# A change to a kernel

A Trainium2 kernel in Tile. Each change is traced through the code before it is run; then its result is given, and at the end why.

## The inputs

From the reference program:

~~~python
D_MODEL = 1024
BATCH = 1
SEQ = 2048
DEPTH = 1
HEAD_DIM = 64
D_MIX = D_MODEL
D_CONV = D_MIX // 2
D_ATTN = D_MIX - D_CONV
N_HEADS = D_ATTN // HEAD_DIM
CONV_WIDTH = 3
DILATED_BRANCHES = ((128, 1), (512, 4), (2048, 16))
BLOCK = 128
D_FF = ((-(-8 * D_MODEL // 3) + 255) // 256) * 256
D_IN = 3 * D_CONV + 3 * D_ATTN
EPS = 1e-6
kernel_name = "hybrid_shortconv_dilated_swa_swiglu"
_drawn_inputs = setup_inputs
def setup_inputs(seed: int = 0) -> dict:
    key = jax.random.key(seed)
    ks = jax.random.split(key, 13)
    f32 = jnp.float32
    def gain(k_, n):
        return 1.0 + 0.05 * jax.random.normal(k_, (DEPTH, n), f32)
    return {
        "x": jax.random.normal(ks[0], (BATCH, SEQ, D_MODEL), f32),
        "g_mix": gain(ks[1], D_MODEL),
        "w_in": jax.random.normal(ks[2], (DEPTH, D_MODEL, D_IN), f32) * D_MODEL ** -0.5,
        "conv_w": jax.random.normal(ks[3], (DEPTH, CONV_WIDTH, D_CONV), f32) * CONV_WIDTH ** -0.5,
        "g_q": gain(ks[4], HEAD_DIM),
        "g_k": gain(ks[5], HEAD_DIM),
        "g_conv_out": gain(ks[6], D_CONV),
        "g_attn_out": gain(ks[7], D_ATTN),
        "w_out": jax.random.normal(ks[8], (DEPTH, D_MIX, D_MODEL), f32) * D_MIX ** -0.5,
        "g_ffn": gain(ks[9], D_MODEL),
        "w_gate": jax.random.normal(ks[10], (DEPTH, D_MODEL, D_FF), f32) * D_MODEL ** -0.5,
        "w_up": jax.random.normal(ks[11], (DEPTH, D_MODEL, D_FF), f32) * D_MODEL ** -0.5,
        "w_down": jax.random.normal(ks[12], (DEPTH, D_FF, D_MODEL), f32) * D_FF ** -0.5,
    }
def setup_inputs(seed=0):
    import zlib
    import numpy as np
    out = dict(_drawn_inputs(seed))
    spreads = {}
    factors = {}
    for name, (base, spread) in spreads.items():
        noise = np.random.default_rng([zlib.crc32(name.encode()), seed]).standard_normal(out[name].shape)
        drawn = base * np.exp(spread * noise) if base else spread * noise
        out[name] = __import__('jax').numpy.asarray(drawn.astype(out[name].dtype))
    for name, factor in factors.items():
        out[name] = (out[name] * factor).astype(out[name].dtype)
    return out
~~~

## The kernel

This version passes the check below. Parts that the changes do not touch are left out, as marked.

~~~python
from contextlib import ExitStack, nullcontext
from itertools import chain, islice
import math
import concourse.bass as bass
import concourse.tile as tile
from concourse import mybir
from concourse.masks import make_identity
F32 = mybir.dt.float32
F16 = mybir.dt.float16
I32 = mybir.dt.int32
AF = mybir.ActivationFunctionType
ALU = mybir.AluOpType
AX = mybir.AxisListType
PSUM = bass.MemoryType.PSUM
DRAM = bass.MemoryType.DRAM
P = 128
S = 2048
D = 1024
KC = D // P
NT = S // P
# ... lines 21 to 23 left out
HD = 64
EPS = 1e-6
class Builder:
# ... lines 27 to 87 left out
    def gains(self, pool, parts, tag, shift):
# ... lines 89 to 91 left out
        for ap in parts:
            n = ap.shape[0] // P
# ... lines 94 to 98 left out
    def weights(self, cols, ux, dst=None, raw=None):
        nc = self.nc
        C = sum(ap.shape[1] for ap in cols)
# ... lines 102 to 104 left out
        for ap in cols:
            n = ap.shape[1]
# ... lines 107 to 116 left out
        sg = self.wsm.tile([P, KC], F32, name="w_sg")
        nc.vector.tensor_scalar_mul(sg, self.g_in[0], s)
        for k in range(KC):
            nc.scalar.activation(wh[:, k], raw[:, k], AF.Copy, scale=sg[:, k:k + 1])
            nc.vector.scalar_tensor_tensor(wl[:, k], raw[:, k], sg[:, k:k + 1], wh[:, k], op0=ALU.mult, op1=ALU.subtract)
# ... lines 122 to 127 left out
    def spill_pair(self, cols, ux, dst, un):
        nc = self.nc
        raws = []
        for ap in cols:
            raw = self.wraw.tile([P, KC, 256], F32, name="wraw")
            nc.sync.dma_start(raw, ap.rearrange("(c p) n -> p c n", p=P))
            raws.append(raw)
        s, u = self.pow2(self.wsm, self.vmax(*(r.rearrange("p k c -> p (k c)") for r in raws)), "w", 13, 13)
        nc.vector.tensor_tensor(un, u, ux, op=ALU.mult)
        sg = self.wsm.tile([P, 4], F32, name="w_sg")
        nc.vector.tensor_scalar(sg, self.g_out[0][:, 4:8], s, 2.0 ** -9, op0=ALU.mult, op1=ALU.mult)
        for i, raw in enumerate(raws):
            wh = self.wsp.tile([P, KC, 256], F16, name="wh")
            wl = self.wsp.tile([P, KC, 256], F16, name="wl")
            for k, f in [(slice(0, 4), s)] + [(4 + k, sg[:, k:k + 1]) for k in range(4)]:
# ... lines 143 to 150 left out
        mm = self.nc.tensor.matmul
        for k in ks:
            self.pe = mm(ps, lhsT=lh(k), rhs=rh(k), start=k == ks[0], stop=False)
            mm(ps, lhsT=lh(k), rhs=rl(k), start=False, stop=False)
            mm(ps, lhsT=ll(k), rhs=rh(k), start=False, stop=k == ks[-1])
            yield
    def transpose(self, out, in_):
        return self.nc.sync.dma_start_transpose(out=out, in_=in_)
    def run(self):
        tc, nc, A = self.tc, self.nc, self.A
        with ExitStack() as ctx:
            cp = ctx.enter_context(tc.tile_pool(name="const", bufs=1))
            self.cp = cp
            dr = self.dr = ctx.enter_context(tc.tile_pool(name="dram", bufs=1, space=DRAM))
            self.d_ya = dr.tile([P, 4, S], F32, name="d_ya")
            self.d_v = [dr.tile([2, S, 2 * HD + 2], F16, name=f"d_v{g}") for g in range(4)]
            self.d_u = [[dr.tile([S, self.W], F32, name=f"d_u{h}_{b}") for b in range(2)] for h in range(H)]
            self.d_wo = [dr.tile([P, 2, KC, 512], F16, name=f"d_wo{g}") for g in range(2)]
            self.d_y = dr.tile([S, 512], F32, name="d_y")
            self.d_x1 = dr.tile([S, D], F32, name="d_x1")
            self.d_h = dr.tile([S // 2, 7, 2 * 512], F16, name="d_h")
            self.d_wd = [dr.tile([P, NF // 2, 2, 512], F16, name=f"d_wd{n}") for n in range(7)]
            self.d_a = dr.tile([P, NF, S], F32, name="d_a")
# ... lines 174 to 180 stand in the diff
            self.wq = ctx.enter_context(tc.tile_pool(name="wq", bufs=2))
            with ExitStack() as c1:
                e = c1.enter_context
                self.psmm = e(tc.tile_pool(name="psmm", bufs=3, space=PSUM))
                self.qk = e(tc.tile_pool(name="qk", bufs=2))
                self.mixer(c1)
                self.fs = ctx.enter_context(tc.tile_pool(name="fs", bufs=1, side="right"))
                self.fw = ctx.enter_context(tc.tile_pool(name="fw", bufs=15, side="right"))
                self.gs = ctx.enter_context(tc.tile_pool(name="gs", bufs=2, side="right"))
                self.psg = ctx.enter_context(tc.tile_pool(name="psg", bufs=4, space=PSUM, side="right"))
                self.out_b()
            self.ffn()
        pass
    def setup(self):
        nc, A, cp = self.nc, self.A, self.cp
        self.g_in = self.gains(cp, [A["g_mix"][0]], "gin", 0)
        make_identity(nc, self.ident32)
        nc.vector.memset(self.ones, 1.0)
        for i, b in enumerate(self.SHIFTS):
            nc.vector.memset(self.eps[:, i:i + 1], 4.0 ** -b * EPS)
        nc.scalar.square(self.ones, self.ones)
        self.yamax = cp.tile([P, 16], F32, name="yamax")
        self.ssa = cp.tile([P, NT], F32, name="ssa")
        self.uq = cp.tile([P, 5], F32, name="uq")
        self.uo = self.uoa = cp.tile([P, 2], F32, name="uo")
        self.ga = cp.tile([P, 2, 4], F32, name="ga")
        self.rau = cp.tile([P, 2, NT], F32, name="rau")
        self.wc = cp.tile([P, 4, 3], F32, name="convw")
        for t in range(3):
            nc.scalar.dma_start(self.wc[:, :, t], A["conv_w"][0, t].rearrange("(c p) -> p c", p=P))
    def norm(self, i, xt, hl):
# ... lines 212 to 214 left out
        for j in range(n):
            nc.sync.dma_start(xt[j], self.A["x"][0][(i + j) * P:(i + j + 1) * P])
            nc.scalar.activation(hl[j][:, 0], xt[j], AF.Square, accum_out=ss[:, j:j + 1])
        r = self.rnorm(self.nxs, ss, n, D, f"nx{n}", self.XS)
        for j in range(n):
            h, l = hl[j][:, 0], hl[j][:, 1]
# ... lines 221 to 223 left out
            for q in range(2):
                self.sp = self.transpose(self.x[c][q][:, :, t], hl[j][:, q])
    def conv_steps(self, j, W, before=None, scratch=None):
# ... lines 227 to 234 left out
        for c in range(S // NC):
# ... lines 236 to 250 left out
            w1 = own[:, 0:2] if own is not None else pair(c, "qT").rearrange("p (a b) -> p a b", a=2)
# ... lines 252 to 262 left out
            else:
                nc.scalar.copy(cu[:, 0:2], prev[:, NC:NC + 2])
# ... lines 265 to 301 left out
    def conv_end(self, g):
        nc, cp = self.nc, self.cp
        o = slice(8 * g, 8 * g + 8)
        s, u = self.pow2(cp, self.vmax(self.yamax[:, o]), f"ya{g}", 13 - 9, 13 - 9)
        nc.vector.tensor_scalar_mul(self.ga[:, g], self.g_out[0][:, 0:4], s)
        v = cp.tile([P, 8], F32, name=f"cv_v{g}")
        nc.vector.tensor_scalar(v, self.ssa[:, o], 1.0 / 512, EPS, op0=ALU.mult, op1=ALU.add)
        r = self.rsqrt(cp, v, 8, f"cvr{g}")
        for m in range(2):
            nc.vector.tensor_scalar(self.rau[:, m, o], r, u, self.uoa[:, m:m + 1], op0=ALU.mult, op1=ALU.mult)
    def mixer(self, ctx):
# ... lines 313 to 316 left out
        with tc.tile_pool(name="keep", bufs=1) as self.keep:
            self.in_and_conv()
            self.attention()
    def in_and_conv(self):
        tc, nc, A = self.tc, self.nc, self.A
        w_in, w_out = A["w_in"][0], A["w_out"][0]
        self.d_wq = [self.dr.tile([P, 2, KC, 384], F16, name=f"d_wq{g}") for g in range(5)]
        with ExitStack() as c:
# ... lines 325 to 327 left out
            xp = self.xp = e(tc.tile_pool(name="nx", bufs=6))
# ... lines 329 to 334 left out
            ux = self.cp.tile([P, 1], F32, name="ux")
# ... lines 336 to 344 left out
            def norm(i, n):
                two = self.qk.tile([P, 2, D], F32, name="qT") if i <= 6 < i + n else None
# ... lines 347 to 350 left out
            for m in range(4):
                spills.append(lambda m=m: self.spill([w_in[:, o + m * P:o + (m + 1) * P] for o in (1536, 2048, 2560)], ux,
                                                     self.d_wq[m], self.uq[:, m:m + 1]))
            spills.append(lambda: self.spill(cols(3), ux, self.d_wq[4], self.uq[:, 4:5]))
            for m in range(2):
                spills.append(lambda m=m: self.spill_pair([w_out[:, 256 * q:256 * (q + 1)] for q in (2 * m, 2 * m + 1)],
                                                          self.g_out[1], self.d_wo[m], self.uo[:, m:m + 1]))
            for j in range(3):
# ... lines 359 to 372 left out
                if j == 1:
                    self.g_out = self.gains(self.cp, [A["g_conv_out"][0], A["g_attn_out"][0]], "gout", 9)
                n = -1
                for step in self.conv_steps(j, W, before):
# ... lines 377 to 379 left out
                    if j < 2 and n == (6, 2)[j]:
                        t1 = self.wq.tile([P, 2, KC, 384], F16, name="wq")
                        with tc.issue_after(self.dve.ins), tc.issue_after(self.sp.ins):
                            u1 = self.weights(cols(j + 1), ux, dst=(t1[:, 0], t1[:, 1]))[2]
                    elif n in ((9, 11), (5, 8, 11), (3, 8))[j]:
                        with tc.issue_after(self.sp.ins):
# ... lines 386 to 392 left out
    def attention(self):
        tc = self.tc
        with ExitStack() as c:
# ... lines 396 to 398 left out
            self.up = e(tc.tile_pool(name="up", bufs=1))
            self.at = e(tc.tile_pool(name="at", bufs=1))
            self.pools(e)
            self.attention_pairs()
    def attention_pairs(self):
# ... lines 404 to 427 left out
        sts = [dict() for _ in range(4)]
        for n, _ in enumerate(self.qkv_steps(0, sts[0])):
# ... lines 430 to 432 left out
        for g in range(4):
            a = self.attn_steps(g, sts[g])
            p = self.qkv_steps(g + 1, sts[g + 1]) if g < 3 else tail
# ... lines 436 to 439 left out
            for n, _ in enumerate(a):
                marks.append(self.pe_av.ins)
# ... lines 442 to 447 left out
    def tail_steps(self):
        nc, cp = self.nc, self.cp
# ... lines 450 to 476 left out
    def out_a(self, p):
# ... lines 478 to 484 left out
        xk = self.qk.tile([P, 2, D], F32, name="kb" if p % 2 else "qT")
# ... lines 486 to 492 left out
        for j in range(2):
# ... lines 494 to 506 left out
            self.x1[p].append(x1)
    def out_b(self):
        tc, nc, A = self.tc, self.nc, self.A
        with ExitStack() as c:
            e = c.enter_context
            op = self.op = e(tc.tile_pool(name="op", bufs=1))
            self.g_ffn = self.gains(self.cp, [A["g_ffn"][0]], "gffn", 0)
            self.u_ffn = self.cp.tile([P, 1], F32, name="u_ffn")
# ... lines 515 to 517 left out
            def prep(p):
# ... lines 519 to 521 left out
                for j in range(2):
                    tt = slice((p + 8 * j) * P, (p + 8 * j + 1) * P)
                    nc.sync.dma_start(yb[:, j, 0:512 - HD], self.d_y[tt, 0:512 - HD])
                ss = self.wsm.tile([P, 2, 2], F32, name="op_ss")
                hl = yh[:, p % 2]
# ... lines 527 to 529 left out
                for q, cs in enumerate((slice(0, cut), slice(cut, 512)) if p < 1 else (slice(0, 512),)):
                    for j in range(2):
                        nc.scalar.activation(hl[:, j, 0, cs], yb[:, j, cs], AF.Square, accum_out=ss[:, q, j:j + 1])
# ... lines 533 to 536 left out
                for j in range(2):
                    nc.scalar.activation(hl[:, j, 0], yb[:, j], AF.Copy, scale=r[:, j:j + 1])
                    nc.vector.scalar_tensor_tensor(hl[:, j, 1], yb[:, j], r[:, j:j + 1], hl[:, j, 0], op0=ALU.mult,
                                                   op1=ALU.subtract)
                    self.sp = self.transpose(mt[:, :, :, j].rearrange("p q k t -> p (q k) t"), hl[:, j].rearrange("p q c -> p (q c)"))
                return mt
            def tiles(p, mt):
# ... lines 544 to 547 left out
                for j in range(2):
# ... lines 549 to 558 left out
                    xs.append(xn)
# ... lines 560 to 568 left out
                for src, q, n in ((xs[0].rearrange("p (a b) -> p a b", a=2), 0, 2), (b22.unsqueeze(1), 2, 1),
                                  (t[:, 0:2], 3, 2), (t[:, 2:4], 5, 2)):
                    o = op.tile([P, n, 2, 512], F16, name=f"hl{q}", bufs=2 if n < 2 else 1)
                    nc.scalar.copy(o[:, :, 0], src)
# ... lines 573 to 577 left out
            for p in range(8):
                nx = prep(p + 1) if p < 7 else None
# ... lines 580 to 582 left out
                for n in {5: (0, 5), 6: (4, 1)}.get(p, ()):
                    with tc.issue_after(self.sp.ins):
                        self.ffn_load(self.big, n, 0, self.TAG[n])
                tiles(p, mt)
                mt = nx
                if p in (3, 5):
                    with tc.issue_after(self.dve.ins), tc.issue_after(self.act.ins), tc.issue_after(self.sp.ins):
                        self.Wn.append(self.left(A[("w_gate", "w_up")[len(self.Wn)]][0], 0))
# ... lines 591 to 598 left out
    def wsplit(self, x, s=None):
        w = self.fw.tile([P, 2, 4, P], F16, name="w")
        if s is None:
            self.nc.scalar.copy(w[:, 0], x)
# ... lines 603 to 607 left out
    def left(self, w, f):
# ... lines 609 to 616 left out
        sg = self.wsm.tile([P, KC], F32, name="w_sg")
        nc.vector.tensor_scalar_mul(sg, self.g_ffn[0], s)
        for k in range(KC):
            nc.scalar.activation(raw[:, k], raw[:, k], AF.Copy, scale=sg[:, k:k + 1])
# ... lines 621 to 655 left out
    def ffn(self):
# ... lines 657 to 659 left out
        with ExitStack() as c:
# ... lines 661 to 663 left out
            fp = e(tc.tile_pool(name="fd", bufs=1))
            amax = fp.tile([P, NP, 8], F32, name="amax")
            self.wpow = fp.tile([P, NP], F32, name="wpow")
            with ExitStack() as c2:
# ... lines 668 to 689 left out
                for f in range(NP):
                    W = Wn
                    for cc in range(2):
# ... lines 693 to 705 left out
                        sg = {}
                        def fin(x, ij, src):
                            if x == 0:
                                t = gp.tile([P, 512], F32, name="sg", bufs=4)
                                nc.scalar.activation(t, src, AF.Silu, scale=ug)
                                sg[ij] = t
                            else:
                                a = gp.tile([P, 512], F32, name="a", bufs=3)
                                nc.vector.scalar_tensor_tensor(a, src, uu, sg[ij], op0=ALU.mult, op1=ALU.mult)
# ... lines 715 to 718 left out
                        for x, (Wx, ps) in enumerate(((Wg, pg), (Wu, pu))):
# ... lines 720 to 725 left out
                            s1c = nc.scalar.copy(s1[x], ps[0])
# ... lines 727 to 742 left out
            with ExitStack() as c2:
# ... lines 744 to 746 left out
                sp = fp
# ... lines 748 to 750 left out
                def load_set(b):
                    f0, f1 = sets[b]
                    n_f = f1 - f0
                    m = sp.tile([P, 4], F32, name="am")
                    nc.vector.tensor_reduce(m[:, 0:n_f], amax[:, f0:f1], axis=AX.X, op=ALU.max)
                    nc.vector.tensor_tensor(m[:, 0:n_f], m[:, 0:n_f], self.wpow[:, f0:f1], op=ALU.mult)
                    s, u = self.pow2(sp, self.vmax(m[:, 0:n_f]), f"a{b}", 12, 24)
                    sf = sp.tile([P, 4], F32, name=f"asf{b}")
# ... lines 759 to 764 left out
                def fetch(b, p):
# ... lines 766 to 768 left out
                    for i in range(2):
                        for h in range(2):
                            self.sp = nc.sync.dma_start(raw[:, 0:n_f, 2 * i + h],
                                              self.d_a[:, f0 + NP * h:f1 + NP * h, (p + 8 * i) * P:(p + 8 * i + 1) * P])
                    return raw
                def prep(b, p, sf, raw):
# ... lines 775 to 783 left out
                    L = [None] * 7
                    for n in self.ORDER:
                        L[n] = self.fw.tile([P, 2, 4, P], F16, name="w")
                        nc.scalar.copy(L[n][:, 0, 0:n_f], src[n])
# ... lines 788 to 833 left out
                st = load_set(0)
                L = prep(0, 0, st[0], fetch(0, 0))
                second = fetch(0, 1)
                sp_ = self.sp
                for i in range(NT):
                    t = xp.tile([P, D], F32, name=f"x1_{i}")
                    x1.append(t)
# ... lines 841 to 844 left out
                for n, (b, p) in enumerate(work):
                    nx = []
                    def ahead():
                        if n + 1 < len(work):
                            b1, p1 = work[n + 1]
                            st1 = load_set(b1) if b1 != b else st
                            nx.extend((prep(b1, p1, st1[0], fetch(b1, p1) if n else second), st1))
                    if n:
                        ahead()
                    run(b, p, L, st[2], st[1], None if n else ahead)
                    if nx:
                        L, st = nx
class Fast(Builder):
    XS = 8
    RATE = 1.95
    def check(self):
        nc = self.nc
        nc.vector.tensor_single_scalar(self.dmin, self.dmin, 2.0 ** -6, op=ALU.is_lt)
        nc.vector.tensor_copy(self.low, self.vmax(self.dmin))
    def otherwise(self):
        rv = self.nc.values_load(self.low[0:1].bitcast(I32), min_val=0, max_val=0x3F800000,
                                 skip_runtime_bounds_check_because="it is 0.0 or 1.0")
        with self.tc.If(rv > 0):
            General(self.tc, self.A).run()
    def in_and_conv(self):
# ... lines 870 to 875 stand in the diff
            self.tmp = e(tc.tile_pool(name="tmp", bufs=3))
            self.cvx = e(tc.tile_pool(name="cvx", bufs=4, space=PSUM))
            self.pstr = e(tc.tile_pool(name="pstr", bufs=1, space=PSUM))
            early, norms = ExitStack(), ExitStack()
            self.cs = early.enter_context(tc.tile_pool(name="cs", bufs=2))
            xp = norms.enter_context(tc.tile_pool(name="nx", bufs=6, side="right"))
            self.nxs = norms.enter_context(tc.tile_pool(name="nxs", bufs=3, side="right"))
            self.setup()
            self.uoa = cp.tile([P, 2], F32, name="uoa")
            self.uc = cp.tile([P, 3], F32, name="uc")
            self.sv = cp.tile([P, 4], F32, name="sv")
            ux = self.ux = cp.tile([P, 1], F32, name="ux")
            nc.vector.tensor_scalar_mul(ux, self.g_in[1], 2.0 ** -self.XS)
            raw0 = self.wq.tile([P, 3, KC, P], F32, name="wq")
            t0 = self.wq.tile([P, 2, KC, 384], F16, name="wq")
            W = [None] * 3
            def first(m):
                cs = slice(m * P, (m + 1) * P)
                W[m] = self.weights([w_in[:, 512 * m:512 * m + P]], ux, dst=(t0[:, 0, :, cs], t0[:, 1, :, cs]),
                                    raw=raw0[:, m])
            def norm(i, n):
                two = self.qk.tile([P, 2, D], F32, name="qT") if i <= 6 < i + n else None
                self.norm(i, [two[:, k - 6] if k in (6, 7) else xp.tile([P, D], F32, name="nx_x") for k in range(i, i + n)],
# ... lines 899 to 914 left out
            for step in self.conv_steps(0, W, before):
# ... lines 916 to 918 left out
                if n == 6:
# ... lines 920 to 923 left out
                    with tc.issue_after(self.dve.ins), tc.issue_after(self.sp.ins):
# ... lines 925 to 930 left out
            for g in range(4):
                Wg = Wn
                for i in range(4):
                    with ExitStack() as behind:
# ... lines 935 to 938 left out
                        if (g, i) == (0, 2):
                            self.g_out = self.gains(cp, [A["g_conv_out"][0], A["g_attn_out"][0]], "gout", 9)
# ... lines 941 to 945 left out
    def operands(self, g):
# ... lines 947 to 956 left out
        sg = self.wsm.tile([P, KC], F32, name="w_sg")
        nc.vector.tensor_scalar_mul(sg, self.g_in[0], s)
        for k in range(KC):
            nc.scalar.activation(raw[:, k], raw[:, k], AF.Copy, scale=sg[:, k:k + 1])
# ... lines 961 to 963 left out
        def split(n, src):
            W[n] = self.ring.tile([P, 2, 4, 192], F16, name="w")
            hi, lo = (W[n][:, q].rearrange("p k (a d) -> p k a d", a=3) for q in range(2))
            nc.scalar.copy(hi, src)
# ... lines 968 to 971 left out
    def qk_constants(self):
        nc, A, kp = self.nc, self.A, self.keep
# ... lines 974 to 993 left out
    def project(self, g, c, W):
# ... lines 995 to 1033 left out
                      nc.vector.scalar_tensor_tensor(vl, fv, sv, vh, op0=ALU.mult, op1=ALU.subtract).ins]
        rows = slice(512 * c, 512 * (c + 1))
        for h in range(2):
            nc.sync.dma_start(self.d_v[g][h, rows].rearrange("(t p) c -> p t c", p=P),
                              vs[:, h].rearrange("p t x d -> p t (x d)"))
        ss, r, t = (fq.tile([P, 16], F32, name=nm) for nm in ("qk_ss", "qkr_y", "qkr_t"))
        nc.vector.tensor_reduce(ss, nv.rearrange("p x b d -> p (x b) d"), axis=AX.X, op=ALU.add)
        nc.scalar.activation(t, ss, AF.Ln, scale=1.0 / HD, bias=self.lnb[:, 0:1])
        nc.scalar.activation(r, t, AF.Exp, scale=-0.5, bias=self.lnb[:, 1:2])
        nc.vector.tensor_scalar(ss, ss, 1.0 / HD, EPS, op0=ALU.mult, op1=ALU.add)
        nc.vector.scalar_tensor_tensor(t, r, -0.5 * 2.0 ** -22, r, op0=ALU.mult, op1=ALU.mult)
        nc.vector.tensor_tensor(t, t, ss, op=ALU.mult)
        nc.vector.scalar_tensor_tensor(r, t, 1.5, r, op0=ALU.add, op1=ALU.mult)
        p = nc.gpsimd
        p.tensor_tensor(nv, fi[:, :, 0:128].rearrange("p x (b d) -> p x b d", b=2),
                        r.rearrange("p (x b) -> p x b", b=2).unsqueeze(3).broadcast_to([P, 8, 2, HD]), op=ALU.mult)
        nk = nv[:, :, 1]
        hl = self.qkhl
        self.marks.append(p.tensor_tensor(nk, nk, self.kgain.unsqueeze(1).broadcast_to([P, 8, HD]), op=ALU.mult).ins)
        for h in range(2):
            q, k = n[:, h, :, 0], n[:, h, :, 1]
            nc.scalar.copy(hl[:, :, h, 0], q)
            nc.scalar.copy(hl[:, :, 2 + h], k.unsqueeze(2).broadcast_to([P, 4, 2, HD]))
            p.tensor_tensor(hl[:, :, h, 1], q, hl[:, :, h, 0], op=ALU.subtract)
# ... lines 1058 to 1063 stand in the diff
        for m in range(3):
            o = 512 * m + (j + 1) * P
            nc.sync.dma_start(raw[:, :, m * P:(m + 1) * P], w_in[:, o:o + P].rearrange("(c p) n -> p c n", p=P))
        s, u = self.pow2(self.wsm, self.vmax(raw.rearrange("p k c -> p (k c)")), "w", 13, 13)
        nc.vector.tensor_tensor(self.uc[:, j:j + 1], u, self.ux, op=ALU.mult)
        sg = self.wsm.tile([P, KC], F32, name="w_sg")
        nc.vector.tensor_scalar_mul(sg, self.g_in[0], s)
        for k in range(KC):
            nc.scalar.activation(raw[:, k], raw[:, k], AF.Copy, scale=sg[:, k:k + 1])
        for m in range(3):
            w = self.tmp.tile([P, 2, KC, P], F16, name="t4")
            src = raw[:, :, m * P:(m + 1) * P]
            nc.scalar.copy(w[:, 0], src)
            nc.gpsimd.tensor_tensor(w[:, 1], src, w[:, 0], op=ALU.subtract)
            nc.sync.dma_start(self.d_wc[j][:, m], w)
    def spill_out(self, half, m):
        nc, w_out = self.nc, self.A["w_out"][0]
        raws = []
        for q in range(2):
            raw = self.tmp.tile([P, 4, 256], F32, name="t4")
            nc.sync.dma_start(raw, w_out[512 * half:512 * (half + 1), 512 * m + 256 * q:512 * m + 256 * (q + 1)]
                              .rearrange("(c p) n -> p c n", p=P))
            raws.append(raw)
        s, u = self.pow2(self.wsm, self.vmax(*(r.rearrange("p k c -> p (k c)") for r in raws)), "w", 13, 13)
        nc.vector.tensor_tensor((self.uoa, self.uo)[half][:, m:m + 1], u, self.g_out[1], op=ALU.mult)
        if half:
            sg = self.wsm.tile([P, 4], F32, name="w_sg")
            nc.vector.tensor_scalar(sg, self.g_out[0][:, 4:8], s, 2.0 ** -9, op0=ALU.mult, op1=ALU.mult)
            parts = [(k, sg[:, k:k + 1]) for k in range(4)]
        else:
            parts = [(slice(0, 4), s)]
        for q, raw in enumerate(raws):
# ... lines 1096 to 1098 left out
            nc.scalar.copy(w[:, 0], raw)
# ... lines 1100 to 1102 left out
    def conv_steps(self, j, W, before=None):
        nc, wc = self.nc, self.wc
        prev = late = None
        for c in range(4):
# ... lines 1107 to 1131 left out
            else:
                nc.scalar.copy(cu[:, 0:2], prev[:, 512:514])
            prev = cu
            nc.vector.scalar_tensor_tensor(cu[:, 2:514], ups, u, y, op0=ALU.mult, op1=ALU.mult)
            nc.scalar.activation(y, cu[:, 2:514], AF.Copy, scale=wc[:, j, 2:3])
            nc.vector.scalar_tensor_tensor(y, cu[:, 1:513], wc[:, j, 1:2], y, op0=ALU.mult, op1=ALU.add)
            nc.vector.scalar_tensor_tensor(y, cu[:, 0:512], wc[:, j, 0:1], y, op0=ALU.mult, op1=ALU.add)
            yield True
            gb, u = yield from gemm(1)
            self.dve = nc.vector.scalar_tensor_tensor(y, gb, u, y, op0=ALU.mult, op1=ALU.mult)
            nc.sync.dma_start(self.d_ya[:, j, t], y)
            at = c % 2 * 8 + 2 * j + c // 2
            nc.vector.tensor_reduce(self.yamax[:, at:at + 1], y, axis=AX.X, op=ALU.max,
                                    apply_absolute_value=True)
            s2 = self.sq[c] if j == 1 else self.cs.tile([P, 512], F32, name="c2", bufs=2)
            nc.scalar.activation(s2, y, AF.Square)
            if j > 1:
                nc.gpsimd.tensor_tensor(self.sq[c], self.sq[c], s2, op=ALU.add)
                s2 = self.sq[c]
            yield True
            late = s2 if j in (0, 3) else None
        self.last = late
    def load_pair(self, g, st):
        nc = self.nc
        for i, (nm, x) in enumerate((("qT", "qT"), ("ka", "ka"), ("kb", "kl"))):
            st[x] = self.qk.tile([P, 2, S], F16, name=nm, bufs=2)
# ... lines 1158 to 1169 stand in the diff
        t = self.vp.tile([P, NT, 2 * HD + 2], F16, name="v", bufs=2)
        if b == 1:
            for n in (0, 2):
                nc.sync.dma_start(t.rearrange("p (n r) c -> p n (r c)", n=4)[:, n:n + 2],
                                  dv.rearrange("(n p r) c -> p n (r c)", n=4, r=4)[:, n:n + 2])
        elif b == 2:
            nc.sync.dma_start(t.rearrange("p r c -> p (r c)"), dv.rearrange("(p r) c -> p (r c)", r=16))
        else:
            nc.sync.dma_start(t, dv.rearrange("(n p) c -> p n c", p=P))
        return t
    def attn_steps(self, g, st, nx):
        nc = self.nc
        uv = self.at.tile([P, 1], F32, name="uv")
        nc.vector.tensor_scalar_mul(uv, self.uq[:, g:g + 1], 2.0 ** 17)
# ... lines 1184 to 1196 stand in the diff
                ts = slice(c, c + n)
                bm = self.at.tile([P, NT], F32, name="bm", bufs=2)[:, 0:n]
                X = [r[:, ts] for r in (U[h, 0], R[h, 1], R[h, 2])]
# ... lines 1200 to 1206 stand in the diff
                nc.vector.tensor_scalar_mul(bm, bm, uv)
                y = self.y7[:, ts] if last else X[0][:, :, 0:HD]
# ... lines 1209 to 1215 stand in the diff
                    return q[:, u * P:(u + n) * P]
                if b == 1:
                    return q16.rearrange("p (x j) (n a) -> p j n x a", j=4, n=4)[:, u % 4, u // 4:u // 4 + n]
                return q16[:, u]
            def keys(u):
                o, d = ((u * P, 1), (u // 4 * 512 + u % 4, 4), (u, 16))[b]
                return [k[:, o:o + (P - 1) * d + 1:d] for k in (ka, kl)]
            step = 4 if b == 1 else 1
            if b == 1:
                tiles = [[4 * n + j for j in (j0, j0 + 1) for n in (n0, n0 + 1)] for n0 in (0, 2) for j0 in (0, 2)]
            else:
                tiles = [list(range(u0, u0 + 4)) for u0 in ((0, 8, 4, 12) if last and b == 0 else range(0, NT, 4))]
            for us in tiles:
                av = self.psav.tile([P, 4, HD + 1], F32, name="av")
                for pr in ((us,) if b == 2 else (us[0:2], us[2:4])):
                    if b == 2:
                        runs = [(u, u, 1) for u in pr]
                    else:
                        u, w = pr
                        runs = [(u, u, 2), (w, w, 1)]
                        if u >= step:
                            runs.insert(0, (u - step, u, 1))
                    at, o = {}, 0
                    sp = self.pss.tile([P, 512], F32, name="s")
                    for kb_, u, n in runs:
                        for i, k in enumerate(keys(kb_)):
                            nc.tensor.matmul(sp[:, o:o + n * P], lhsT=k, rhs=queries(u, n), start=i == 0, stop=i == 1)
# ... lines 1243 to 1255 stand in the diff
                    for u in pr:
                        ops = [(et[:, x, at[kb_, u]], Vb[:, kb_, c:c + HD + 1]) for x, c in ((0, 0), (0, HD + 1), (1, 0))
                               for kb_ in (u - step, u) if (kb_, u) in at]
                        for n_, (p_, v_) in enumerate(ops):
                            self.pe_av = nc.tensor.matmul(av[:, us.index(u)], lhsT=p_, rhs=v_, start=n_ == 0,
# ... lines 1261 to 1270 stand in the diff
                du = self.d_u[2 * g + h][b - 1]
                if b == 1:
                    for x in range(4):
                        nc.sync.dma_start(du.rearrange("(n a x r) c -> x a n (r c)", n=4, x=4, r=4)[x],
                                          Ub.rearrange("p (n r) c -> p n (r c)", n=4)[32 * x:32 * x + 32])
                else:
                    nc.sync.dma_start(du.rearrange("(p r) c -> p (r c)", r=16), Ub.rearrange("p r c -> p (r c)"))
# ... lines 1278 to 1284 stand in the diff
        self.psav = e(tc.tile_pool(name="psav", bufs=2, space=PSUM))
    def few(self):
# ... lines 1287 to 1303 stand in the diff
        nc.vector.tensor_scalar(self.bound, m, -HD ** 0.5, 15 * math.log(2.0), op0=ALU.mult, op1=ALU.add)
    def attention(self):
        with self.tc.tile_pool(name="q16", bufs=1) as self.q16:
            super().attention()
    def attention_pairs(self):
        nc, at = self.nc, self.at
        self.cs = at
        self.sq = [self.row[:, 0:512], self.row[:, 512:1024]] + [at.tile([P, 512], F32, name=f"sq{c}") for c in (2, 3)]
# ... lines 1312 to 1318 stand in the diff
                pass
        marks, done, lag = [], 0, 12
        n = 0
        for g in range(4):
            for _ in self.attn_steps(g, sts[g], sts[g + 1]):
                marks.append(self.pe_av.ins)
                with self.tc.issue_after(marks[n - lag]) if n >= lag else nullcontext():
                    while done < self.RATE * (n + 1):
                        next(fill, None)
                        done += 1
                n += 1
        for _ in fill:
            pass
    def fill(self):
        nc = self.nc
        def load(j):
            t = self.wq.tile([P, 3, 2, KC, P], F16, name="wq")
            nc.sync.dma_start(t, self.d_wc[j])
            return t
        t = load(0)
        for j in range(3):
            nx = load(j + 1) if j < 2 else None
            yield from self.conv_steps(j + 1, [(t[:, m, 0], t[:, m, 1], self.uc[:, j:j + 1])
                                               for m in range(3)])
            t = nx
        yield from self.tail_out()
class General(Builder):
    W = HD + 2
    RATES = (4.52, 3.49, 3.2, 2.1)
    def qkv_steps(self, g, st):
# ... lines 1349 to 1353 left out
        st["u"] = u
        yield
        qT = self.qk.tile([P, 2, 4, 4, P], F16, name="qT")
        ka, kl = (self.qk.tile([P, 4, 2, 512], F16, name=nm, bufs=2) for nm in ("ka", "kb"))
        dv = self.d_v[g]
        for i in range(0, NT, 4):
# ... lines 1360 to 1393 left out
            hl = self.qkhl
            for h in range(2):
                q, k = n4[:, :, h], n4[:, :, 2 + h]
                nc.scalar.copy(hl[:, h, :, 0], q)
                nc.scalar.copy(hl[:, 2 + h], k.unsqueeze(2).broadcast_to([P, 4, 2, HD]))
                nc.gpsimd.tensor_tensor(hl[:, h, :, 1], q, hl[:, h, :, 0], op=ALU.subtract)
                nc.gpsimd.tensor_tensor(hl[:, 4 + h, :, 0], k, hl[:, 2 + h, :, 0], op=ALU.subtract)
            for n_, dst in enumerate((qT.rearrange("p h j n t -> p (h j) n t")[:, :, i // 4],
                                      ka[:, i // 4].rearrange("p h (j t) -> p (h j) t", j=4),
                                      kl[:, i // 4].rearrange("p h (j t) -> p (h j) t", j=4))):
                self.transpose(dst, hl[:, 2 * n_:2 * n_ + 2].rearrange("p h j x d -> p (h j x d)"))
            yield
        st.update(qT=qT, ka=ka, kl=kl)
    def load_v(self, g, h, b):
        nc = self.nc
        dv = self.d_v[g][h]
        t = self.vp.tile([P, NT, 2 * HD + 2], F16, name="v", bufs=2)
# ... lines 1411 to 1415 left out
        else:
            for r in range(4):
                nc.sync.dma_start(t[32 * r:32 * r + 32], dv.rearrange("(n p r) c -> r p n c", n=NT, r=4)[r])
        return t
    def attn_steps(self, g, st):
        nc = self.nc
        uv = self.at.tile([P, 1], F32, name="uv")
        nc.vector.tensor_scalar_mul(uv, st["u"], 2.0 ** 20)
        V, U, R = {}, {}, {}
        for h, b in [(h, b) for h in range(2) for b in (1, 2, 0)]:
            qT = st["qT"][:, h]
            ka, kl = (st[x][:, :, h] for x in ("ka", "kl"))
            if b == 1:
                qn = self.at.tile([P, S], F16, name="qn", bufs=1)
                for n in range(4):
                    nc.gpsimd.tensor_copy(qn[:, n * 512:(n + 1) * 512].rearrange("p (t j) -> p t j", j=4),
                                          qT[:, :, n].rearrange("p j t -> p t j"))
            V[h, b] = self.load_v(g, h, b)
            last = g == 3 and h == 1
            def combine(c, n):
                ts = slice(c, c + n)
                bm = self.at.tile([P, NT], F32, name="bm", bufs=2)[:, 0:n]
                w = self.at.tile([P, 3, NT], F32, name="cw", bufs=2)[:, :, 0:n]
                X = [r[:, ts] for r in (U[h, 0], R[h, 1], R[h, 2])]
                nc.vector.tensor_tensor(bm, X[0][:, :, HD + 1], X[1][:, :, HD + 1], op=ALU.min)
                nc.vector.tensor_tensor(bm, bm, X[2][:, :, HD + 1], op=ALU.min)
                for q in range(3):
                    nc.vector.tensor_tensor(w[:, q], bm, X[q][:, :, HD + 1], op=ALU.subtract)
                nc.scalar.activation(w, w, AF.Exp)
                X = [x[:, :, 0:HD + 1] for x in X]
                e = nc.vector if last else nc.gpsimd
                for q in range(3):
                    e.tensor_tensor(X[q], X[q], w[:, q].unsqueeze(2).broadcast_to([P, n, HD + 1]), op=ALU.mult)
                e.tensor_tensor(X[1], X[1], X[2], op=ALU.add)
                e.tensor_tensor(X[0], X[0], X[1], op=ALU.add)
                nc.vector.reciprocal(bm, X[0][:, :, HD])
                nc.vector.tensor_scalar_mul(bm, bm, uv)
                y = self.y7[:, ts] if last else X[0][:, :, 0:HD]
                e.tensor_tensor(y, X[0][:, :, 0:HD], bm.unsqueeze(2).broadcast_to([P, n, HD]), op=ALU.mult)
                if not last:
                    i = (2 * g + h) * HD
                    nc.sync.dma_start(self.d_y.rearrange("(t p) c -> p t c", p=P)[:, :, i:i + HD], y)
            Ub = U[h, b] = self.up.tile([P, NT, HD + 2], F32, name="u", bufs=3)
            Vb = V[h, b]
            def query(u):
                if b == 0:
                    return qn[:, u * P:(u + 1) * P]
                if b == 1:
                    return qT[:, u % 4, u // 4]
                return qT[:, u % 4].rearrange("p n t -> p (n t)")[:, u // 4::4]
# ... lines 1466 to 1477 left out
            mask = self.masks[b == 0]
            def has_prev(u):
                return 1 if (b == 0 and u > 0) or (b == 1 and u >= 4) else 0
            for u0 in (0, 8, 4, 12) if last and b == 0 else range(0, NT, 4):
                av = self.psav.tile([P, 4, HD + 1], F32, name="av")
                four = not has_prev(u0 + 3)
                for us in (range(u0, u0 + 4),) if four else (range(u0, u0 + 2), range(u0 + 2, u0 + 4)):
                    blocks = [(u, x) for u in us for x in range(1 - has_prev(u), 2)]
                    nb = len(blocks)
                    at = {u: slice(P * blocks.index((u, 1 - has_prev(u))), P * blocks.index((u, 1)) + P) for u in us}
                    sp = self.pss.tile([P, 512], F32, name="s")
                    for u in us:
# ... lines 1490 to 1492 left out
                        for x in range(len(hi)):
                            o = sp[:, at[u].start + x * w:at[u].start + (x + 1) * w]
                            nc.tensor.matmul(o, lhsT=query(u), rhs=hi[x], start=True, stop=False)
                            nc.tensor.matmul(o, lhsT=query(u), rhs=lo[x], start=False, stop=True)
                    sm = self.ep.tile([P, 512], F32, name="sm", bufs=2) if four else sp
                    for u in us:
                        nc.vector.tensor_tensor_reduce(sm[:, at[u]], sp[:, at[u]], mask[:, P - P * has_prev(u):256],
                                                       accum_out=Ub[:, u, HD + 1:HD + 2], op0=ALU.add,
                                                       op1=ALU.min, scale=self.nkap, scalar=3e38)
                    et = self.ep.tile([P, 8, P], F16, name="et", bufs=4)[:, 0:2 * nb]
                    for u in us:
                        nc.scalar.activation(sm[:, at[u]], sm[:, at[u]], AF.Exp, scale=-1.0, bias=Ub[:, u, HD + 1:HD + 2])
                    w = nb * P
                    if four:
# ... lines 1507 to 1509 left out
                        nc.scalar.copy(et[:, 0:nb], pt)
                        nc.vector.tensor_tensor(et[:, nb:2 * nb], pt, et[:, 0:nb], op=ALU.subtract)
                    else:
                        eh = self.ep.tile([P, 8 * P], F16, name="eh", bufs=4)[:, 0:2 * w]
                        nc.scalar.copy(eh[:, 0:w], sm[:, 0:w])
                        nc.vector.tensor_tensor(eh[:, w:2 * w], sm[:, 0:w], eh[:, 0:w], op=ALU.subtract)
                        self.transpose(et, eh)
                    for u in us:
# ... lines 1518 to 1520 left out
                        for n_, (p_, v_) in enumerate(ops):
                            self.pe_av = nc.tensor.matmul(av[:, u - u0], lhsT=p_, rhs=v_, start=n_ == 0,
                                                          stop=n_ == len(ops) - 1)
                    yield
                nc.scalar.copy(Ub[:, u0:u0 + 4, 0:HD + 1], av)
                if last and b == 0:
                    combine(u0, 4)
            if b > 0:
                du = self.d_u[2 * g + h][b - 1]
                if b == 1:
                    nc.sync.dma_start(du.rearrange("(n p r) c -> p n (r c)", n=4, r=4),
                                      Ub.rearrange("p (n r) c -> p n (r c)", n=4))
                else:
                    nc.sync.dma_start(du.rearrange("(p r) c -> p (r c)", r=16), Ub.rearrange("p r c -> p (r c)"))
                t = R[h, b] = self.up.tile([P, NT, HD + 2], F32, name=f"r{b}")
                nc.sync.dma_start(t, du.rearrange("(b p) c -> p b c", p=P))
            elif not last:
                combine(0, NT)
    def pools(self, e):
        tc = self.tc
        self.pss = e(tc.tile_pool(name="pss", bufs=3, space=PSUM))
        self.pst = e(tc.tile_pool(name="pst", bufs=1, space=PSUM))
        self.psav = e(tc.tile_pool(name="psav", bufs=1, space=PSUM))
    def few(self):
        return self.pst.tile([P, 4, P], F32, name="pt")[:, 0, 0:4]
    def constants(self, m, u):
        nc = self.nc
        self.masks = []
        for name, pattern in (("mask", [[1, P]]), ("mask4", [[1, 4], [4, 32]])):
            mask = self.at.tile([P, 256], F32, name=name)
            nc.gpsimd.memset(mask, 0.0)
            for x, sg in ((0, 1), (1, -1)):
                m = mask[:, x * P:(x + 1) * P]
                if len(pattern) > 1:
                    m = m.rearrange("p (j t) -> p j t", j=4)
                nc.gpsimd.affine_select(m, m, pattern=[[sg * a, n] for a, n in pattern], compare_op=ALU.is_ge,
                                        fill=-1e30, base=0, channel_multiplier=-sg)
            self.masks.append(mask)
# ... lines 1559 to 1566 left out
def kernel(**inputs):
# ... lines 1568 to 1574 left out
    for name in _INS:
        a = _np.ascontiguousarray(inputs[name])
        arrays[f"in_{name}_dram"] = a
        args[name] = nc.dram_tensor(f"in_{name}_dram", a.shape, _mybir.dt.from_np(a.dtype), kind="ExternalInput").ap()
    out = nc.dram_tensor("out_0_dram", (1, S, D), F32, kind="ExternalOutput").ap()
# ... lines 1580 to 1584 left out
~~~

## The check

Each version is built for the chip and then run in the instruction-level simulator with its race detector on. The run must end, and the outputs must be finite and agree with the reference within bounds. A version can fail by a data race, a semaphore race, a deadlock, NaN or inf, wrong values, a read of memory that it has not written, or a refusal by the build. The simulator fills memory that was never written with NaN and refuses most reads of bytes that still belong to an earlier tile. Tile gives a tile its slot at its first write; tiles of one tag take their slots in the order in which the code first writes them, while other ready work may be reordered; a deadlock over slots is found when the kernel is built.

## Change 1, to the kernel above

~~~diff
--- before.py
+++ after.py
@@ -174,7 +174,7 @@
             self.ident32 = cp.tile([P, P], F32, name="ident32")
             self.ones = cp.tile([P, 1], F32, name="ones")
             self.eps = cp.tile([P, 3], F32, name="eps")
-            self.dmin = cp.tile([P, 11], F32, name="dmin")
+            self.dmin = cp.tile([P, 18], F32, name="dmin")
             self.low = cp.tile([P, 1], F32, name="low")
             self.wsm = ctx.enter_context(tc.tile_pool(name="wsm", bufs=3))
             self.big = ctx.enter_context(tc.tile_pool(name="big", bufs=1))
@@ -870,6 +870,7 @@
         tc, nc, A = self.tc, self.nc, self.A
         w_in, cp, dr = A["w_in"][0], self.cp, self.dr
         self.d_wc = [dr.tile([P, 3, 2, KC, P], F16, name=f"d_wc{j}") for j in range(3)]
+        self.d_q16 = [dr.tile([S, 2 * P], F16, name=f"d_q16{g}") for g in range(4)]
         self.d_qk = [dr.tile([S, 6 * P], F16, name=f"d_qk{g}") for g in range(4)]
         with ExitStack() as c:
             e = c.enter_context
@@ -1058,6 +1059,9 @@
             p.tensor_tensor(hl[:, :, 4 + h, 0], k, hl[:, :, 2 + h, 0], op=ALU.subtract)
         nc.sync.dma_start(self.d_qk[g][rows].rearrange("(j p) c -> p j c", p=P),
                           hl.rearrange("p j i x d -> p j (i x d)"))
+        for a in range(8):
+            nc.sync.dma_start(self.d_q16[g].rearrange("(r c j a) e -> c a r j e", r=NT, c=4, j=4)[c, a],
+                              hl[16 * a:16 * a + 16, :, 0:2].rearrange("p j i x d -> p j (i x d)"))
     def spill_conv(self, j):
         nc, w_in = self.nc, self.A["w_in"][0]
         raw = self.wq.tile([P, KC, 384], F32, name="wq")
@@ -1158,12 +1162,9 @@
             for c in range(4):
                 o = slice(512 * c, 512 * (c + 1))
                 self.transpose(st[x][:, :, o], self.d_qk[g][o, 256 * i:256 * (i + 1)])
-        st.setdefault("q16", [None, None])
-    def regroup(self, st, h):
-        t = st["q16"][h] = self.q16.tile([P, NT, P], F16, name="q16", bufs=2)
-        for n in range(4):
-            self.nc.gpsimd.tensor_copy(t[:, :, 32 * n:32 * n + 32],
-                                       st["qT"][:, h, 512 * n:512 * (n + 1)].rearrange("p (a r) -> p r a", r=NT))
+        st["q16"] = self.q16.tile([P, 2, NT, P], F16, name="q16", bufs=2)
+        for r in range(0, NT, 4):
+            self.transpose(st["q16"][:, :, r:r + 4].rearrange("p h r a -> p h (r a)"), self.d_q16[g][P * r:P * (r + 4)])
     def load_v(self, g, h, b):
         nc = self.nc
         dv = self.d_v[g][h]
@@ -1184,13 +1185,9 @@
         U, R = {}, {}
         for h, b in [(h, b) for h in range(2) for b in (1, 2, 0)]:
             q, ka, kl = (st[x][:, h] for x in ("qT", "ka", "kl"))
-            q16 = st["q16"][h]
-            if (h, b) == (0, 2):
-                self.regroup(st, 1)
+            q16 = st["q16"][:, h]
             if (h, b) == (1, 1) and g < 3:
                 self.load_pair(g + 1, nx)
-            if (h, b) == (1, 0) and g < 3:
-                self.regroup(nx, 0)
             Vb = self.load_v(g, h, b)
             last = g == 3 and h == 1
             def combine(c, n):
@@ -1200,7 +1197,7 @@
                 e = nc.vector if last else nc.gpsimd
                 e.tensor_tensor(X[1], X[1], X[2], op=ALU.add)
                 e.tensor_tensor(X[0], X[0], X[1], op=ALU.add)
-                d = 2 * g + h + c // 4
+                d = 2 * (2 * g + h) + c // n
                 nc.vector.tensor_reduce(self.dmin[:, d:d + 1], X[0][:, :, HD], axis=AX.X, op=ALU.min)
                 nc.vector.tensor_scalar_max(bm, X[0][:, :, HD], 2.0 ** -7)
                 nc.vector.reciprocal(bm, bm)
@@ -1209,7 +1206,7 @@
                 e.tensor_tensor(y, X[0][:, :, 0:HD], bm.unsqueeze(2).broadcast_to([P, n, HD]), op=ALU.mult)
                 if not last:
                     i = (2 * g + h) * HD
-                    nc.sync.dma_start(self.d_y.rearrange("(t p) c -> p t c", p=P)[:, :, i:i + HD], y)
+                    nc.sync.dma_start(self.d_y.rearrange("(t p) c -> p t c", p=P)[:, ts, i:i + HD], y)
             Ub = U[h, b] = self.up.tile([P, NT, HD + 1], F32, name="u", bufs=3)
             def queries(u, n):
                 if b == 0:
@@ -1243,13 +1240,17 @@
                         for x in range(n):
                             at[kb_, u + x * step] = slice(o + x * P, o + (x + 1) * P)
                         o += n * P
-                    if b < 2:
-                        nc.vector.tensor_tensor(sp[:, 0:o], sp[:, 0:o], self.masks[b][:, 512 - o:512], op=ALU.add)
                     e = self.ep.tile([P, 512], F32, name="sm", bufs=3)[:, 0:o]
                     nc.scalar.activation(e, sp[:, 0:o], AF.Exp, scale=self.kap, bias=self.bound)
-                    if b == 2:
-                        nc.gpsimd.affine_select(e, e, pattern=[[0, 4], [1, P]], compare_op=ALU.is_ge, fill=0.0, base=0,
-                                                channel_multiplier=-1)
+                    bl = e.rearrange("p (n c) -> p n c", c=P)
+                    d0 = o // P % 2
+                    for m, sg in ((bl, 1),) if b == 2 else ((bl[:, 1 - d0::2], 1), (bl[:, d0::2], -1)):
+                        pattern = [[0, m.shape[1]], [sg, P]]
+                        if b == 1:
+                            m = m.rearrange("p n (j t) -> p n j t", j=4)
+                            pattern[1:] = [[sg, 4], [4 * sg, 32]]
+                        nc.gpsimd.affine_select(m, m, pattern=pattern, compare_op=ALU.is_ge, fill=0.0, base=0,
+                                                channel_multiplier=-sg)
                     et = self.ep.tile([P, 2, 512], F16, name="et", bufs=4)[:, :, 0:o]
                     nc.scalar.copy(et[:, 0], e)
                     nc.vector.tensor_tensor(et[:, 1], e, et[:, 0], op=ALU.subtract)
@@ -1261,10 +1262,10 @@
                                                           stop=n_ == len(ops) - 1)
                     yield
                 if b == 1:
-                    nc.scalar.copy(Ub.rearrange("p (n r) c -> p r n c", n=4)[:, us[0] % 4:us[0] % 4 + 2, us[0] // 4:us[0] // 4 + 2],
-                                   av.rearrange("p (r n) c -> p r n c", r=2))
+                    nc.vector.tensor_copy(Ub.rearrange("p (n r) c -> p r n c", n=4)[:, us[0] % 4:us[0] % 4 + 2, us[0] // 4:us[0] // 4 + 2],
+                                          av.rearrange("p (r n) c -> p r n c", r=2))
                 else:
-                    nc.scalar.copy(Ub[:, us[0]:us[0] + 4], av)
+                    nc.vector.tensor_copy(Ub[:, us[0]:us[0] + 4], av)
                 if last and b == 0:
                     combine(us[0], 4)
             if b > 0:
@@ -1278,7 +1279,8 @@
                 t = R[h, b] = self.up.tile([P, NT, HD + 1], F32, name=f"r{b}")
                 nc.sync.dma_start(t, du.rearrange("(b p) c -> p b c", p=P))
             elif not last:
-                combine(0, NT)
+                combine(0, 8)
+                combine(8, 8)
     def pools(self, e):
         tc = self.tc
         self.pss = e(tc.tile_pool(name="pss", bufs=3, space=PSUM))
@@ -1287,17 +1289,6 @@
         return self.pss.tile([P, 512], F32, name="s")[:, 0:4]
     def constants(self, m, u):
         nc = self.nc
-        self.masks = []
-        for b in range(2):
-            mask = self.keep.tile([P, 512], F32, name=f"mask{b}")
-            nc.gpsimd.memset(mask, 0.0)
-            for x in range(4):
-                sg = 1 if x % 2 else -1
-                t = mask[:, x * P:(x + 1) * P].rearrange("p (x a) -> p x a", x=4)
-                pattern = [[32 * sg, 4], [sg, 32]] if b == 0 else [[sg, 4], [4 * sg, 32]]
-                nc.gpsimd.affine_select(t, t, pattern=pattern, compare_op=ALU.is_ge, fill=-1e30, base=0,
-                                        channel_multiplier=-sg)
-            self.masks.append(mask)
         self.kap = self.keep.tile([P, 1], F32, name="kap")
         nc.vector.tensor_scalar_mul(self.kap, u, HD ** -0.5 * 2.0 ** -22)
         self.bound = self.keep.tile([P, 1], F32, name="bound")
@@ -1312,7 +1303,6 @@
         self.y7 = self.row.rearrange("p (t d) -> p t d", d=HD)
         sts = [dict() for _ in range(5)]
         self.load_pair(0, sts[0])
-        self.regroup(sts[0], 0)
         fill = self.fill()
         with self.tc.issue_after(self.pe.ins):
             for _ in islice(fill, 24):
~~~

### Trace

1. The diff, in order.
 - `dmin` grows from 11 to 18 columns.
 - Four DRAM tiles `d_q16{g}` of [2048, 256] F16 are added.
 - `project` adds eight `nc.sync` DMAs per chunk from `hl` into `d_q16[g]`.
 - `load_pair` allocates one `q16` tile [P, 2, 16, 128] (bufs=2) and fills it with four DMA transposes. `regroup` and its calls go.
 - `attn_steps` takes `st["q16"][:, h]`.
 - `combine` changes the index `d` and the `d_y` store takes `ts`.
 - The additive masks go. `affine_select` on `e` replaces them for all b.
 - The `av` evacuation moves from ScalarE to VectorE.
 - `combine(0, NT)` becomes two halves.
 - The mask tiles in `keep` go.

2. `dmin` index. `d = 2 * (2 * g + h) + c // n`. For g=0, h=0, c=0 and 8 with n=8 it gives 0 and 1. For g=1, h=1 it gives 6 and 7. For g=3, h=0 it gives 12 and 13. The last head calls `combine(us[0], 4)` with us[0] = 0, 8, 4, 12, giving 14, 16, 15, 17. That makes 18 distinct columns, all written before `check` reads the tile, so no NaN column remains.

3. Row order of `d_q16`. The view `"(r c j a) e -> c a r j e"` with r=16, c=4, j=4 leaves a=8, so row = 128r + 32c + 8j + a. The source `hl[16a:16a+16, :, 0:2]` has partition p = 16a + r, which by the `d_qk` store `"(j p) c -> p j c"` is token 512c + 128j + 16a + r. Its residue mod 16 is r and token//16 = 32c + 8j + a. For c=0, j=0, a=0 the rows are 128r. For c=3, j=3, a=7 they are 128r + 127. All 2048 rows are covered once over 4 chunks times 8 DMAs. Both sides have shape [16, 4, 256]. The SBUF side steps partitions only in dim 0, as the Trainium skill's DMA page requires, and no destination element is named twice.

4. Does the transpose deliver what `regroup` built? The old tile had t[:, r, 32n+a] = token 512n + 16a + r, which is index token//16 in column order. The new one transposes rows 128r to 128(r+4), [512, 256], into `"p h r a -> p h (r a)"`, [128, 2, 512]. This is the shape of the existing transposes from `d_qk[g][o, 256 * i:256 * (i + 1)]`. For r=0 it fills r 0..3, for r=12 it fills 12..15. Columns 0:256 hold i=0,1, which are the two heads with hi and lo in x, the same content as `qT`. The contents agree element for element.

5. Who orders DRAM write against read? The Trainium skill's DMA page says one queue does not order two DMAs and a completion wait is needed. `d_q16` is a pool tile from `dr` like `d_qk`, so the write and the transpose that reads it are both tracked accesses and get a wait. Both transposing sets go through `nc.sync.dma_start_transpose`, one stream, so the crossbar corruption between streams does not arise here. `hl` is rewritten by the next chunk only after its tracked DMA readers.

6. Could the `q16` slots deadlock? Pair 0 takes slot 0 before the loop. Pair 1 takes slot 1 at (h, b) = (1, 1) of g=0, while pair 0 is still read at (1, 1) and (1, 2). Pair 2 wants slot 0 at (1, 1) of g=1, and pair 0's last reader, (1, 2) of g=0, was written earlier in the code. Pair 3 stands likewise with pair 1. The transposes waiting on SP come after everything that pair's predecessor needs. No cycle forms.

7. Space. `q16` goes from 2 × 4 KiB to 2 × 8 KiB, so +8 KiB. The masks removed are 2 × 512 × 4 = 4 KiB, and `dmin` adds 28 bytes. Net growth is about 4 KiB per partition during attention. The total depends on tiles in left-out lines and cannot be formed. This stays a residual risk.

8. Mask parity. With a previous block, runs give prev, diag, prev, diag, o=512, d0=0. Then `bl[:, 1::2]` gets sg=1 and `bl[:, 0::2]` gets sg=-1. Without it, o=384, d0=1: blocks 0 and 2 are diagonal, `bl[:, 0::2]` with sg=1 and count 2; block 1 is previous, sg=-1, count 1. The old slice `[:, 512 - o:512]` gave the same signs. For b=2, four diagonal blocks, `[[0, 4], [1, P]]` as before.

9. Mask geometry. For b=0 the condition is sg·(t − p) ≥ 0 over linear t, equal to the old 32x + a. For b=1 the query view has columns (x, a) with token 512n + 16a + 4x + j, so the index in the residue class is x + 4a. The keys use step 4, index p. The pattern `[sg, 4], [4 * sg, 32]` with multiplier -sg gives sg·(x + 4a − p) ≥ 0. The operand is [P, n, 4, 32], three free dims, matched by a three-entry pattern. GpSimd touches only `e`, an SBUF tile, so its PSUM ban is respected.

10. Can exp of unmasked future scores overflow? `bound` is −8m + 15 ln 2, a bound on all normalised query-key products, not only causal ones. The b=2 path already exponentiated unmasked scores under it. Values stay near or below 2^15, fit F16, and become 0.0 exactly where masked. The old path gave exp of about −1e30 scaled by `kap`, also 0. `sp[:, 0:o]` is fully written by matmuls.

11. Order around `e`: ScalarE exp, two in-place selects, then `nc.scalar.copy(et[:, 0], e)` and the subtraction. Each touches a tracked tile, so the readers wait for both selects. Removing the PSUM add drops one VectorE writer of `sp`; exp reads `sp` directly after the matmuls.

12. Evacuation by `nc.vector.tensor_copy`. The source is one F32 PSUM input and the target F32 SBUF. The b=1 views are [P, 2, 2, 65] on both sides. VectorE may read PSUM, and bank accesses by different engines are serialized per tile.

13. Split `combine`. `ts` is 0:8 and 8:16, and X, `bm[:, 0:n]` and `y` all have 8 blocks. The store `[:, ts, i:i+HD]` is [P, 8, 64] on both sides. The halves together cover the rows that `out_b` reads from `d_y`.

14. Do readers of removed names survive? `self.masks` in the printed Fast code is read only in the removed lines; General builds its own in its own `constants`. `regroup` has no printed caller left.

15. Weighing. No certain fault was found. The riskiest new access is the permuted `d_q16` write and its transpose, closed by row = 128r + 32c + 8j + a matching the old column order. What remains is the unprovable 4 KiB of SBUF growth and the builder's acceptance of the three-entry select pattern. The forecast is a pass.

Verdict before the run: it passes the check (chance of passing: 84 in 100).

### Result

The version passed the check.

## Why change 1 passed

A near version read memory that it had not written, or went out of bounds:

~~~text
RuntimeError: Attempt to read data for sbuf tensor dmin_97 (id: 9) accessed memory that's partially uninitialized
~~~

From that version to this one:

~~~diff
--- before.py
+++ after.py
@@ -175,5 +175,5 @@
             self.ones = cp.tile([P, 1], F32, name="ones")
             self.eps = cp.tile([P, 3], F32, name="eps")
-            self.dmin = cp.tile([P, 32], F32, name="dmin")
+            self.dmin = cp.tile([P, 18], F32, name="dmin")
             self.low = cp.tile([P, 1], F32, name="low")
             self.wsm = ctx.enter_context(tc.tile_pool(name="wsm", bufs=3))
~~~

The place that could most easily have broken is the size of `dmin`. `check` reads the whole tile with `tensor_single_scalar(self.dmin, self.dmin, ...)`, so every column needs a writer.

Apart from `check`, which overwrites the tile in place as it reads it, the only printed writer is the `tensor_reduce` in the Fast `combine`, at `d = 2 * (2 * g + h) + c // n`. Seven heads call `combine(0, 8)` and `combine(8, 8)`, which write columns 0 to 13. The last head calls `combine(us[0], 4)` with `us[0]` 0, 8, 4, 12, which writes 14, 16, 15, 17. That is 14 + 4 = 18 columns, exactly `cp.tile([P, 18], F32, name="dmin")`.

The near version differs only in that declaration: 32 columns. Columns 18 to 31, 14 of them, have no writer. Its message names `dmin_97` as "partially uninitialized", which fits the whole-tile read; likely the one in `check`, since the message names no instruction. Before the change the sizes also matched: 7 heads at one column each plus 4 made 11.

The rule that decides the case, no read of memory never written, is the checker's and stands in the message. On a chip (not run), the extra columns would hold leftover values, and one below `2.0 ** -6` would make `self.low` 1.0.

The trace in hindsight. The forecast was right. Step 2 decided it: it listed the columns up to 17 and counted 18, the very fact that the near version's message turns on. 

Some steps lean on lines left out. Step 2's "all written before `check` reads the tile" needs the call site of `check`. Step 10 needs what `m` in `constants` holds. Step 14 speaks only for printed callers.

Step 7's 8 KiB of growth less 4 KiB of masks, plus 28 bytes, is right; the pass settles that it fits. It also settles that the build accepts the three-entry select pattern and found no slot deadlock in the new `q16` path, and that the simulator found no race there.

To carry over. When a change alters the index of a statistics tile that is later read whole, list every index that the calls write and compare the set with the declared width: too wide leaves columns unwritten.
